# A change to a kernel

A Trainium2 kernel in raw Bass. Each change is traced through the code before it is run; then its result is given, and at the end why.

## The inputs

From the reference program:

~~~python
D_MODEL = 2048
BATCH = 1
SEQ = 256
DEPTH = 1
BRANCH_W = D_MODEL // 2
N_BRANCHES = 3
CONV_A_WIDTH = 31
ATT_PATTERNS = ((128, 1), (512, 4), (2048, 16))
ATT_GROUPS = len(ATT_PATTERNS)
ATT_HEADS = 8
ATT_HEAD_DIM = BRANCH_W // ATT_HEADS
ATT_W = ATT_GROUPS * ATT_HEADS * ATT_HEAD_DIM
ATT_BLOCK = 128
CONV_C_WIDTH = 3
OFF_Q = 2 * BRANCH_W
OFF_K = OFF_Q + ATT_W
OFF_V = OFF_K + ATT_W
OFF_C = OFF_V + ATT_W
OFF_G = OFF_C + 3 * BRANCH_W
N_IN = OFF_G + N_BRANCHES * D_MODEL
MOE_EXPERTS = 64
MOE_TOPK = 8
MOE_GROUPS = 8
MOE_TOPK_GROUPS = 4
MOE_FFN = D_MODEL // 8
MOE_SHARED_FFN = MOE_FFN
MOE_ROUTED_SCALE = 2.5
MOE_BLOCK = 128
LN_EPS = 1e-5
NEG_INF = -1e30
kernel_name = "hybrid_gated_conformer_dilated_shortconv_moe"
_drawn_inputs = setup_inputs
def setup_inputs(seed: int = 0) -> dict:
    key = jax.random.key(seed)
    ks = jax.random.split(key, 21)
    L, D, F = DEPTH, D_MODEL, MOE_FFN
    beta = (8.0 * DEPTH) ** -0.25
    def nrm(k, shape, scale):
        return jax.random.normal(k, shape, jnp.float32) * scale
    return {
        "x": nrm(ks[0], (BATCH, SEQ, D), 1.0),
        "w_in": nrm(ks[1], (L, D, N_IN), D ** -0.5),
        "conv_a_w": nrm(ks[2], (L, CONV_A_WIDTH, BRANCH_W), CONV_A_WIDTH ** -0.5),
        "conv_a_b": nrm(ks[3], (L, BRANCH_W), 0.01),
        "ln_a_g": 1.0 + nrm(ks[4], (L, BRANCH_W), 0.01),
        "ln_a_b": nrm(ks[5], (L, BRANCH_W), 0.01),
        "conv_c_w": nrm(ks[6], (L, CONV_C_WIDTH, BRANCH_W), CONV_C_WIDTH ** -0.5),
        "w_branch": nrm(ks[7], (L, N_BRANCHES, BRANCH_W, D), BRANCH_W ** -0.5),
        "w_out": nrm(ks[8], (L, D, D), D ** -0.5 * beta),
        "ln1_g": 1.0 + nrm(ks[9], (L, D), 0.01),
        "ln1_b": nrm(ks[10], (L, D), 0.01),
        "router_w": nrm(ks[11], (L, D, MOE_EXPERTS), D ** -0.5),
        "router_bias": nrm(ks[12], (L, MOE_EXPERTS), 0.01),
        "w_gate": nrm(ks[13], (L, MOE_EXPERTS, D, F), D ** -0.5),
        "w_up": nrm(ks[14], (L, MOE_EXPERTS, D, F), D ** -0.5),
        "w_down": nrm(ks[15], (L, MOE_EXPERTS, F, D), F ** -0.5 * beta),
        "ws_gate": nrm(ks[16], (L, D, MOE_SHARED_FFN), D ** -0.5),
        "ws_up": nrm(ks[17], (L, D, MOE_SHARED_FFN), D ** -0.5),
        "ws_down": nrm(ks[18], (L, MOE_SHARED_FFN, D), MOE_SHARED_FFN ** -0.5 * beta),
        "ln2_g": 1.0 + nrm(ks[19], (L, D), 0.01),
        "ln2_b": nrm(ks[20], (L, D), 0.01),
    }
def setup_inputs(seed=0):
    import zlib
    import numpy as np
    out = dict(_drawn_inputs(seed))
    spreads = {}
    factors = {'conv_a_b': 3.419, 'ln_a_g': 4.488, 'ln_a_b': 10.77, 'ln2_g': 33.893, 'ln2_b': 33.377}
    for name, (base, spread) in spreads.items():
        noise = np.random.default_rng([zlib.crc32(name.encode()), seed]).standard_normal(out[name].shape)
        drawn = base * np.exp(spread * noise) if base else spread * noise
        out[name] = __import__('jax').numpy.asarray(drawn.astype(out[name].dtype))
    for name, factor in factors.items():
        out[name] = (out[name] * factor).astype(out[name].dtype)
    return out
~~~

## The kernel

This version passes the check below. Parts that the changes do not touch are left out, as marked.

~~~python
from contextlib import ExitStack
import concourse.bass as bass
from concourse import mybir
P = 128
F32 = mybir.dt.float32
F32R = mybir.dt.float32r
I32 = mybir.dt.int32
U32 = mybir.dt.uint32
ACT = mybir.ActivationFunctionType
ALU = mybir.AluOpType
AX_X = mybir.AxisListType.X
KB = 1024
N_GROUPS_ATT = 3
# ... lines 14 to 25 left out
class Unit:
    def __init__(self, base, length, i, j):
        self.n = base + length * i + j
        self.ring = j % 4
        self.bank = j % 2
        self.half = j % 2
        self.raw = (j // 2) % 2
        self.raw_count = base // 4 + (length // 4) * i + j // 4 + 1
        self.bank_count = base // 2 + (length // 2) * i + j // 2
        self.first = isinstance(i, int) and base + length * i + j < 4
        self.first_bank = isinstance(i, int) and base + length * i + j < 2
class ExpertUnit:
    def __init__(self, first, q, c, j):
        self.n = 24 * q + c
        self.ring = c % 4
        self.loads = 6 * q + (c - first) // 4 + 1
        self.j = j
def build(nc, x, w_in, conv_a_w, conv_a_b, ln_a_g, ln_a_b, conv_c_w, w_branch, w_out, ln1_g, ln1_b,
# ... lines 44 to 46 left out
    TOK = x.shape[1]
# ... lines 48 to 50 left out
    CT = C // P
    TAPS_A = conv_a_w.shape[1]
    TAPS_C = conv_c_w.shape[1]
    HEADS = CT
    ATT_W = N_GROUPS_ATT * C
# ... lines 56 to 58 left out
    E = w_gate.shape[1]
# ... lines 60 to 68 left out
    HALF = HEADS // 2
# ... lines 70 to 72 left out
    with ctx:
        base0 = -(-nc.sbuf_base // 32) * 32
        def at(name, shape, dt, kb):
            return nc.alloc_sbuf_tensor_at(name, shape, dt, offset=base0 + int(kb * KB))
# ... lines 77 to 87 left out
        q_k = at("q_k", [P, 2 * N_GROUPS_ATT, HALF, TOK], F32, 128)
        q_t, k_t = q_k[:, 0:N_GROUPS_ATT, :, :], q_k[:, N_GROUPS_ATT:, :, :]
        v_rows = at("v_rows", [P, N_GROUPS_ATT, HALF, TT, P], F32, 152)
        merged = at("merged", [P, KT, TOK], F32, 128)
        branch_hi = at("branch_hi", [P, CT, TOK], F32R, 144)
        branch_lo = at("branch_lo", [P, CT, TOK], F32R, 152)
        a_mean = at("a_mean", [P, TOK], F32, 160)
        a_rstd = at("a_rstd", [P, TOK], F32, 161)
        branch = at("branch", [P, 3, CT, TOK], F32, 164)
        att_p = [at(f"att_p{r}", [P, N_GROUPS_ATT * 2 * P], F32, 180 + 3 * r) for r in range(2)]
# ... lines 98 to 104 stand in the diff
        gates = at("gates", [P, CT, TOK], F32, 197)
        zeros = at("zeros", [P, 512], F32, 186)
        par = at("par", [P, CT, N_PAR], F32, 205)
        ident = at("ident", [P, P], F32, 206.25)
        ones = at("ones", [P, P], F32, 206.75)
        tiny = at("tiny", [P, 64], F32, 207.25)
        jobs = at("jobs", [P, 1], I32, 207.59375)
        neg_max = [tiny[:, r:r + 1] for r in range(2)]
# ... lines 113 to 157 left out
        masked = at("masked", [P, TT, E], F32, 197.5)
# ... lines 159 to 171 left out
        stats = at("stats", [P, TT, 4, 6], F32, 204.625)
        before = at("before", [P, P], F32, 205)
        my_row = at("my_row", [P, TT, TOPK], F32, 206)
        my_idx = at("my_idx", [P, TT, TOPK], U32, 206.0625)
        my_w = at("my_w", [P, TT, TOPK], F32, 206.125)
        ps_proj = [nc.alloc_psum_tensor(f"ps_proj{r}", [P, 512], F32) for r in range(2)]
        ps_s = [nc.alloc_psum_tensor(f"ps_s{r}", [P, 1024], F32) for r in range(2)]
# ... lines 179 to 184 stand in the diff
        out2 = out[0]
        w_in_v = w_in[0].rearrange("(t p) c -> p t c", p=P)
        w_branch_v = w_branch[0].rearrange("n (t p) c -> p (n t) c", p=P)
        w_out_v = w_out[0].rearrange("(t p) c -> p t c", p=P)
        gate_v = w_gate[0].rearrange("e (p t) f -> e p (t f)", p=P)
        up_v = w_up[0].rearrange("e (p t) f -> e p (t f)", p=P)
        down_v = w_down[0].rearrange("e (t p) c -> e p t c", p=P)
# ... lines 192 to 194 left out
        s_x, s_par, s_const, s_residue, s_turned, s_xhi, s_xlo = map(sem, (
            "s_x", "s_par", "s_const", "s_residue", "s_turned", "s_xhi", "s_xlo"))
# ... lines 197 to 199 left out
        s_scored, s_masked, s_exp, s_norm, s_pturn, s_pt, s_av, s_att = map(sem, (
            "s_scored", "s_masked", "s_exp", "s_norm", "s_pturn", "s_pt", "s_av", "s_att"))
# ... lines 202 to 210 left out
        s_w = [sem(f"s_w{r}") for r in range(4)]
        s_select, s_gathered, s_xthi, s_xtlo, s_sig, s_hidden, s_hturned, s_hthi, s_htlo, s_y, s_yw = map(sem, (
            "s_select", "s_gathered", "s_xthi", "s_xtlo", "s_sig", "s_hidden", "s_hturned", "s_hthi", "s_htlo",
            "s_y", "s_yw"))
        s_mine, s_ln2p, s_done, s_used, s_turned_par, s_par_t, s_jobs = map(sem, (
            "s_mine", "s_ln2p", "s_done", "s_used", "s_turned_par", "s_par_t", "s_jobs"))
        s_jobsel, s_turning = map(sem, ("s_jobsel", "s_turning"))
# ... lines 218 to 224 stand in the diff
                                ("cb", CT // 4, 4), ("gb", 6, 12), ("out", KT // 4, 4)):
            segs.append(seg(name, n, length, units))
            units += n * length
        at_seg = {s["name"]: s for s in segs}
        BASE_OUT = at_seg["out"]["base"]
        def chunk(name, i, c):
            if name in ("qk0", "v0", "qk1", "v1"):
                first = {"qk": 0, "v0": 6, "v1": 6}[name if name in ("v0", "v1") else "qk"]
                col = OFF_Q + first * C + i * C + int(name[-1]) * (C // 2) + c * 256
            elif name == "aval":
                col = i * 512 + c * 256
            elif name == "agate":
                col = C + i * 512 + c * 256
            elif name in ("cb", "cc", "ch"):
                col = OFF_C + ("cb", "cc", "ch").index(name) * C + i * 512 + c * 256
# ... lines 240 to 248 left out
        def raw_half(u, w):
            if w:
                return raw[u.raw][:, :].rearrange("p (t c) -> p t c", t=CT)[:, :, u.half * 256:u.half * 256 + 256]
            return raw[u.raw][:, :].rearrange("p (t c) -> p t c", t=KT)[:, :, u.half * P:u.half * P + P]
# ... lines 253 to 256 left out
        def pair_out(j):
            if j // 2 == 0:
                return ps_s[0][:, 512 * (j % 2):512 * (j % 2) + 2 * P]
            return ps_proj[j % 2][:, 0:2 * P]
        def stream(eng, per_unit, evacuate, after=lambda name, i, j: None):
            prev = None
            for s in segs:
                def body(i, s=s, prev=prev):
                    for j in range(s["len"]):
                        u = Unit(s["base"], s["len"], i, j)
                        per_unit(s["name"], i, j, u)
                        if j >= 3:
                            evacuate(s["name"], i, j - 3, Unit(s["base"], s["len"], i, j - 3))
                        elif not (isinstance(i, int) and i == 0):
                            jj = s["len"] + j - 3
                            evacuate(s["name"], i - 1, jj, Unit(s["base"], s["len"], i - 1, jj))
                        elif prev is not None:
                            jj = prev["len"] + j - 3
# ... lines 275 to 286 stand in the diff
        JOB = LAST_DOWN + 2
        assert units % 4 == 0
        def expert_unit(q, k, j):
            if isinstance(q, int) and q == 0 and k == 0:
                return ExpertUnit(units, 0, FIRST + j, j)
            return ExpertUnit(units, q, FIRST - 2 + 6 * k + j, j)
        def experts_stream(eng, per_unit, event):
# ... lines 294 to 296 left out
            def body(q, before):
                todo = before + [(q, k, j) for k, j in steps(q)]
                for at_unit in range(len(before), len(todo)):
                    qq, k, j = todo[at_unit]
                    per_unit(qq, k, expert_unit(qq, k, j))
                    if at_unit >= 3:
                        qq, k, j = todo[at_unit - 3]
                        event(qq, k, expert_unit(qq, k, j))
            tail = steps(1)[-3:]
            body(0, [])
            with eng.Fori(1, QUADS - 1) as q:
                body(q, [(q - 1, k, j) for k, j in tail])
            body(QUADS - 1, [(QUADS - 2, k, j) for k, j in tail])
# ... lines 310 to 312 left out
        def evacuated(eng, name):
            for r in range(2):
                eng.wait_ge(s_ev[r], at_seg[name]["base"] // 2)
        def layer_norm_rows(eng, g, b, n):
# ... lines 317 to 319 left out
            eng.wait_ge(s_dve, dve_done(8))
            for tt in range(TT):
                nc.vector.bn_aggr(mean_var[:, tt, :], stats[:, tt, :, :]).then_inc(s_dve, 1)
            eng.wait_ge(s_dve, dve_done(2))
            nc.vector.tensor_scalar(var_eps, mean_var[:, :, 1], LN_EPS, None, ALU.add).then_inc(s_var, 1)
            eng.wait_ge(s_std, n + 1)
            nc.vector.reciprocal(rstd, std).then_inc(s_dve, 1)
            eng.wait_ge(s_dve, dve_done(1))
            for tt in range(TT):
                nc.vector.tensor_scalar(acc[:, tt, :], acc[:, tt, :], mean_var[:, tt, 0:1], rstd[:, tt:tt + 1],
                                        ALU.subtract, ALU.mult).then_inc(s_dve, 1)
                eng.wait_ge(s_dve, dve_done(1))
                if tt == 0:
                    eng.wait_ge(s_ln2p if n else s_lnp, 32)
# ... lines 334 to 343 left out
        def _(sp):
            for s in segs:
                def body(i, s=s):
                    for c in range(s["len"] // 2):
                        u = Unit(s["base"], s["len"], i, 2 * c)
                        if not u.first:
                            sp.wait_ge(s_lo, u.n - 2)
                        if s["name"] == "gb" and c >= 4:
                            dst = raw[u.raw][:, :].rearrange("p (t c) -> p t c", t=CT)
                        else:
                            dst = raw[u.raw][:, :].rearrange("p (t c) -> p t c", t=KT)
                        sp.dma_start(dst, chunk(s["name"], i, c)).then_inc(s_raw[u.raw], 16)
                body(0)
                with sp.Fori(1, s["n"]) as i:
                    body(i)
# ... lines 359 to 374 left out
            with sp.Fori(0, MAX_JOBS // 4) as i:
# ... lines 376 to 387 left out
        def _(pool):
            pool.memset(ident[:, :], 0.0).then_inc(s_pool, 1)
            pool.memset(ones[:, :], 1.0).then_inc(s_const, 1)
            pool.wait_ge(s_pool, pool_done(1))
            pool.affine_select(out=ident[:, :], in_=ident[:, :], compare_op=ALU.not_equal, fill=1.0, base=0,
                               pattern=[[-1, P]], channel_multiplier=1).then_inc(s_const, 1)
            pool.iota(dist[:, :], pattern=[[-1, 2 * P]], base=P, channel_multiplier=1).then_inc(s_const, 1)
            pool.memset(a_pad[:, :, 0:TAPS_A - 1], 0.0).then_inc(s_const, 1)
            pool.wait_ge(s_residue, 3)
            for g in range(N_GROUPS_ATT):
                m = mask[:, g, :, :].rearrange("p a b -> p (a b)")
                pool.affine_select(out=m, in_=m, compare_op=ALU.is_ge, fill=MASKED, base=P,
# ... lines 400 to 402 left out
            pool.affine_select(out=m, in_=m, compare_op=ALU.is_ge, fill=MASKED, base=0,
                               pattern=[[1, 2 * P]], channel_multiplier=-1).then_inc(s_const, 1)
# ... lines 405 to 407 left out
                pool.wait_ge(s_mm, 2 * n + 1)
                row = E * SLOTS + n * P
                pool.dma_start(y_dram[row:row + P, :].rearrange("p (b c) -> p b c", c=512),
                               zeros[:, :].unsqueeze(1).to_broadcast([P, D // 512, 512])).then_inc(s_cleared, 16)
            for j in range(CT):
                pool.wait_ge(s_asig, j + 1)
                row = a_pad[:, j, TAPS_A - 1:]
# ... lines 415 to 421 stand in the diff
                w = 4 * i + k
                pool.wait_ge(s_gated, w + 1)
                if not (isinstance(w, int) and w == 0):
                    pool.wait_ge(s_added, w)
                m = merged[:, bass.ds((i % 2) * CT + 2 * k, 2), :]
                pool.tensor_tensor(m, m, gated[k % 2][:, :, :], ALU.add).then_inc(s_added, 1)
            for k in range(4):
                add_branch(0, k)
            with pool.Fori(1, 6) as i:
# ... lines 431 to 438 left out
            pool.iota(iota_slot[:, :], pattern=[[1, TOK]], base=0, channel_multiplier=0,
                      allow_small_or_imprecise_dtypes=True).then_inc(s_tab, 1)
            pool.iota(row_base[:, :], pattern=[[SLOTS, E]], base=1, channel_multiplier=0,
                      allow_small_or_imprecise_dtypes=True).then_inc(s_tab, 1)
            pool.iota(tok_no, pattern=[[P, TT]], base=0, channel_multiplier=1,
# ... lines 444 to 446 left out
            pool.affine_select(out=before[:, :], in_=before[:, :], compare_op=ALU.is_ge, fill=0.0, base=-1,
# ... lines 448 to 456 left out
            with pool.Fori(0, E) as e:
# ... lines 458 to 462 left out
            with pool.Fori(0, MAX_JOBS) as i:
# ... lines 464 to 480 left out
        def _(act):
# ... lines 482 to 486 left out
            for n in range(8):
                act.wait_ge(s_turned, n + 1)
                tt, t = n // 4, n % 4 * 4
                nc.scalar.activation(x_hi[:, t:t + 4, tt * P:(tt + 1) * P],
                                     turn_ring[n % 2].rearrange("p (t c) -> p t c", t=4), ACT.Copy).then_inc(s_xhi, 1)
            def split(name, i, j, u):
                if u.half == 0:
                    act.wait_ge(s_raw[u.raw], 16 * u.raw_count)
                if not u.first:
                    act.wait_ge(s_mm, u.n - 3)
                w = wide(name, j)
                nc.scalar.activation(tiles(w_hi, u, w), raw_half(u, w), ACT.Copy).then_inc(s_hi, 1)
            def evacuate(name, i, j, u):
                if name in ("ch", "cb", "out") or wide(name, j):
# ... lines 501 to 503 left out
                if name in ("qk0", "qk1"):
                    both = q_k[:, bass.ds(i, 1), j, :]
                    ins = nc.scalar.activation(both.rearrange("p a c -> p (a c)"), ps, ACT.Copy)
                elif name in ("v0", "v1"):
                    m = j // 2 * 2
                    dst = v_rows[:, bass.ds(i, 1), m:m + 2, j % 2, :].rearrange("p a h c -> p (a h) c")
                    ins = nc.scalar.activation(dst, pair_out(j).rearrange("p (h c) -> p h c", h=2), ACT.Copy)
                elif name == "aval":
                    dst = a_pad[:, bass.ds(4 * i + j, 1), TAPS_A - 1:].rearrange("p a c -> p (a c)")
                    if j == 0 and isinstance(i, int):
                        act.wait_ge(s_const, 4)
                    ins = nc.scalar.activation(dst, ps, ACT.Copy)
                elif name == "agate":
# ... lines 517 to 524 left out
                elif name == "cc":
                    if j == 0 and isinstance(i, int):
                        act.wait_ge(s_const, 6)
                    dst = c_pad[:, bass.ds(4 * i + j, 1), TAPS_C - 1:].rearrange("p a c -> p (a c)")
                    ins = nc.scalar.activation(dst, ps, ACT.Copy)
                else:
                    if j == 0 and not (isinstance(i, int) and i == 0):
                        act.wait_ge(s_gated, 4 * i)
                    elif j == 0:
# ... lines 534 to 568 stand in the diff
                if first and last and name == "cb":
                    act.wait_ge(s_avar, 1)
                    nc.scalar.activation(a_rstd[:, :], a_mean[:, :], ACT.Sqrt).then_inc(s_astd, 1)
                    act.wait_ge(s_anorm, 1)
                    for c in range(CT):
                        nc.scalar.activation(branch[:, 0, c, :], branch[:, 0, c, :], ACT.Silu,
                                             scale=par[:, c, TAPS_A + 1:TAPS_A + 2],
                                             bias=par[:, c, TAPS_A + 2:TAPS_A + 3]).then_inc(s_aout, 1)
                if name == "gb" and j == 6:
                    if first:
                        act.wait_ge(s_aout, CT)
                        evacuated(act, "gb")
                    nc.scalar.activation(branch_hi[:, :, :],
                                         branch[:, bass.ds(i // 2, 1), :, :].rearrange("p n t c -> p (n t) c"),
                                         ACT.Copy).then_inc(s_brhi, 1)
                if name == "out" and first and j == 2:
                    act.wait_ge(s_added, 24)
                    for c in range(4):
                        nc.scalar.activation(merged_hi[:, 4 * c:4 * c + 4, :], merged[:, 4 * c:4 * c + 4, :],
                                             ACT.Copy).then_inc(s_mhi, 1)
            stream(act, split, evacuate, after)
            def expert_split(u):
                act.wait_ge(s_w[u.ring], 16 * u.loads)
                act.wait_ge(s_mm, u.n - 3)
                nc.scalar.activation(w_hi[:, u.ring, :], exp_raw[u.ring][:, :], ACT.Copy).then_inc(s_hi, 1)
            def take_gathered(g):
                for t in range(KT // 2):
                    act.wait_ge(s_gathered, KT * g + 2 * t + 1)
                    nc.scalar.activation(xt_hi[:, 2 * t:2 * t + 2, :].rearrange("p a c -> p (a c)"),
                                         gathered[2 * t % 3], ACT.Copy).then_inc(s_xthi, 1)
# ... lines 599 to 609 left out
            for tt in range(TT):
                act.wait_ge(s_ln, tt + 1)
                nc.scalar.activation(h_hi[:, tt, :].rearrange("p (t q) -> p t q", t=KT),
                                     acc[:, tt, :].rearrange("p (q t) -> p t q", t=KT), ACT.Copy).then_inc(s_hhi, 1)
# ... lines 614 to 616 left out
            nc.scalar.activation(scores[:, :, :], ps_s[1][:, 0:TT * E].rearrange("p (a e) -> p a e", a=TT),
# ... lines 618 to 623 left out
            nc.scalar.activation(sh_ht_hi[:, :, :], turn_ring[0].rearrange("p (f c) -> p f c", f=FT),
                                 ACT.Copy).then_inc(s_shthi, 1)
            def take_hidden(e, r):
                act.wait_ge(s_hturned, e + 2)
                nc.scalar.activation(ht_hi[r][:, :, :], turn_ring[0][:, 0:FT * SLOTS].rearrange("p (f c) -> p f c", f=FT),
                                     ACT.Copy).then_inc(s_hthi, 1)
            def take_rows(e, n):
# ... lines 631 to 633 left out
                for half in range(2):
                    nc.scalar.activation(y_rows[:, half * 1024:(half + 1) * 1024], down_out[half][0:SLOTS, :],
                                         ACT.Copy).then_inc(s_y, 1)
# ... lines 637 to 654 left out
            with act.Fori(0, MAX_JOBS // 4) as i:
# ... lines 656 to 669 left out
        def _(dve):
            dve.wait_ge(s_const, 4)
# ... lines 672 to 679 left out
            for r in range(2):
                dve.wait_ge(s_turned_par, r + 1)
                nc.vector.tensor_copy(par[:, 4 * r:4 * r + 4, :],
                                      ps_s[1][:, r * 512:r * 512 + 4 * N_PAR].rearrange("p (a b) -> p a b", b=N_PAR)
# ... lines 684 to 695 left out
                                        ALU.subtract).then_inc(s_lo, 1)
            def evacuate(name, i, j, u):
                if not (name in ("ch", "cb", "out") or wide(name, j)):
                    return
                dve.wait_ge(s_mm, u.n + 1)
                if name == "ch":
                    n = 4 * i + j
# ... lines 703 to 708 stand in the diff
                    dve.wait_ge(s_ev[u.bank], u.bank_count + 1)
                    y = branch[:, 2, bass.ds(n, 1), :].rearrange("p a c -> p (a c)")
                    for k in range(TAPS_C):
                        v = c_pad[:, bass.ds(n, 1), k:k + TOK].rearrange("p a c -> p (a c)")
                        w = par[:, bass.ds(n, 1), TAPS_A + 3 + k:TAPS_A + 4 + k].rearrange("p a c -> p (a c)")
                        if k == 0:
                            ins = nc.vector.tensor_scalar(y, v, w, None, ALU.mult)
# ... lines 716 to 719 left out
                elif name == "cb":
                    y = branch[:, 2, bass.ds(4 * i + j, 1), :].rearrange("p a c -> p (a c)")
# ... lines 722 to 728 left out
                else:
                    k = j - 8
                    w = 4 * i + k
                    if not (isinstance(w, int) and w < 2):
                        dve.wait_ge(s_added, w - 1)
                    if k == 0:
                        dve.wait_ge(s_ev[0], u.bank_count)
                        dve.wait_ge(s_ev[1], u.bank_count)
                    nc.vector.tensor_tensor(gated[k % 2][:, :, :].rearrange("p a c -> p (a c)"), ps_proj[u.bank][:, :],
                                            gates[:, 2 * k:2 * k + 2, :].rearrange("p a c -> p (a c)"),
# ... lines 739 to 747 stand in the diff
                    p = att_p[r][:, 0:3 * kt * P].rearrange("p (g k) -> p g k", g=N_GROUPS_ATT)
                    m = mask[:, :, 2 - kt:2, :].rearrange("p g a b -> p g (a b)")
                    nc.vector.tensor_tensor_reduce(p, ps_s[r][:, 0:3 * kt * P].rearrange("p (g k) -> p g k", g=N_GROUPS_ATT),
# ... lines 751 to 763 stand in the diff
                    nc.vector.tensor_scalar(att_p[r][:, 0:3 * kt * P], att_p[r][:, 0:3 * kt * P], row_rcp[r], None,
                                            ALU.mult).then_inc(s_norm, 1)
            def conv_tap(tap, const):
                if const and tap == 0:
                    dve.wait_ge(s_glu, CT)
                    dve.wait_ge(s_par_t, 2)
                else:
                    dve.wait_ge(s_conv, CT * tap)
                for c in range(CT):
                    v = a_pad[:, c, bass.ds(tap, TOK)]
                    w = par[:, c, bass.ds(tap, 1)]
                    y = branch[:, 0, c, :]
                    if const and tap == 0:
                        ins = nc.vector.tensor_scalar(y, v, w, par[:, c, TAPS_A:TAPS_A + 1], ALU.mult, ALU.add)
                    else:
                        ins = nc.vector.scalar_tensor_tensor(out=y, in0=v, scalar=w, in1=y, op0=ALU.mult, op1=ALU.add)
# ... lines 780 to 795 stand in the diff
                    dve.wait_ge(s_dve, dve_done(1))
                    nc.vector.tensor_tensor(branch[:, 0, :, :], branch[:, 0, :, :],
                                            a_mean[:, :].unsqueeze(1).to_broadcast([P, CT, TOK]),
                                            ALU.subtract).then_inc(s_acent, 1)
                if first and j == 3 and name == "cb":
                    dve.wait_ge(s_asum, 2)
                    nc.vector.tensor_scalar(a_mean[:, :], ps_s[0][:, 512:512 + TOK], 1.0 / C, LN_EPS, ALU.mult,
# ... lines 803 to 806 left out
                    nc.vector.tensor_tensor(branch[:, 0, :, :], branch[:, 0, :, :],
                                            a_mean[:, :].unsqueeze(1).to_broadcast([P, CT, TOK]),
                                            ALU.mult).then_inc(s_anorm, 1)
                if name == "gb" and j == 6:
                    dve.wait_ge(s_brhi, i + 1)
                    nc.vector.tensor_tensor(branch_lo[:, :, :],
                                            branch[:, bass.ds(i // 2, 1), :, :].rearrange("p n t c -> p (n t) c"),
                                            branch_hi[:, :, :].bitcast(F32), ALU.subtract).then_inc(s_brlo, 1)
                if name == "out" and first and j == 2:
# ... lines 816 to 881 left out
            step(nc.vector.tensor_tensor(by_group(masked), by_group(choice), spread(group_in), ALU.mult))
            step(nc.vector.tensor_tensor(by_group(masked), by_group(masked), spread(group_out), ALU.add))
            batch(nc.vector.max(best[:, tt, :], masked[:, tt, :]) for tt in range(TT))
            batch(nc.vector.match_replace(left[:, tt, :], best[:, tt, :], masked[:, tt, :], CHOSEN) for tt in range(TT))
# ... lines 886 to 889 left out
            step(nc.vector.tensor_tensor(slot_of[:, :, :], slot_of[:, :, :],
                                         ps_s[1][:, 512:512 + TT * E].rearrange("p (a e) -> p a e", a=TT), ALU.add))
            nc.vector.tensor_copy(count_of[:, :], ps_s[1][:, 512 + TT * E:512 + (TT + 1) * E]).then_inc(s_counted, 1)
# ... lines 893 to 909 left out
            for tt in range(TT):
                dve.wait_ge(s_shd, tt + 1)
                for half in range(2):
                    cols = acc[:, tt, half * 1024:(half + 1) * 1024]
                    nc.vector.scalar_tensor_tensor(out=cols, in0=cols, scalar=ALPHA, in1=down_out[half][:, :],
                                                   op0=ALU.mult, op1=ALU.add).then_inc(s_shacc, 1)
            def outputs_of_tokens():
# ... lines 917 to 943 left out
                step(nc.vector.tensor_scalar(masked[:, :, :], slot_of[:, :, :], float(SLOTS), None, ALU.is_ge))
                step(nc.vector.tensor_tensor(masked[:, :, :], masked[:, :, :],
# ... lines 946 to 948 left out
                step(nc.vector.tensor_tensor(row_of[:, :, :], row_of[:, :, :], masked[:, :, :], ALU.add))
# ... lines 950 to 961 left out
            def event(q, k, u):
                e = 4 * q + k
                first = isinstance(q, int) and q == 0
# ... lines 965 to 974 left out
                if u.j == 4 and k == 2 and first:
# ... lines 976 to 979 left out
            with dve.Fori(0, MAX_JOBS // 4) as i:
                with dve.If(n_jobs > 4 * i):
                    for k in range(4):
                        e = dve.value_load(job_expert[0:1, bass.ds(4 * i + k, 1)], min_val=0, max_val=E - 1)
                        first = dve.value_load(job_first[0:1, bass.ds(4 * i + k, 1)], min_val=0,
                                               max_val=(BLOCKS - 1) * SLOTS)
                        for tt in range(TT):
                            ins = nc.vector.tensor_scalar(select[:, tt, k * SLOTS:(k + 1) * SLOTS],
                                                          iota_slot[:, bass.ds(first, SLOTS)],
# ... lines 989 to 1010 left out
        def _(pe):
            pe.wait_ge(s_const, 2)
            pe.wait_ge(s_par, 16 * 5)
            for r in range(2):
                for c in range(4):
                    ins = pe.transpose(ps_s[1][:, r * 512 + c * N_PAR:r * 512 + (c + 1) * N_PAR],
                                       par_rows[:, (4 * r + c) * P:(4 * r + c + 1) * P], ident[0:N_PAR, 0:N_PAR])
                ins.then_inc(s_turned_par, 1)
            def turn_tokens(rows, first, seen, seen_base):
                for n in range(8):
# ... lines 1021 to 1023 left out
                    for k in range(4):
                        ins = pe.transpose(turn_ring[n % 2][:, k * P:(k + 1) * P],
                                           rows[:, tt, (t + k) * P:(t + k + 1) * P], ident[:, :])
# ... lines 1027 to 1030 left out
            def multiply(name, i, j, u):
                if by_pair(name) and j % 2 == 0:
                    return
                pe.wait_ge(s_lo, u.n + 1)
                if by_pair(name):
                    for r in range(2):
                        pe.wait_ge(s_ev[r], u.bank_count - 1)
                elif not u.first_bank:
                    pe.wait_ge(s_ev[u.bank], u.bank_count)
                w = wide(name, j)
                hi, lo = tiles(w_hi, u, w), tiles(w_lo, u, w)
                ps = ps_proj[u.bank]
                if w:
                    if j == 8:
                        pe.wait_ge(s_brlo, i + 1)
                    for half in range(2):
                        n = 0
                        for t in range(CT):
                            for a, b in ((hi, branch_hi), (hi, branch_lo), (lo, branch_hi)):
                                ins = pe.matmul(ps[:, half * TOK:(half + 1) * TOK], a[:, t, half * P:(half + 1) * P],
                                                b[:, t, :], start=(n == 0), stop=(n == 3 * CT - 1))
                                n += 1
                elif by_pair(name):
                    hi, lo = (a[:, u.ring - 1:u.ring + 1, :].rearrange("p r (t c) -> p r t c", t=KT) for a in (w_hi, w_lo))
                    m_hi, m_lo = (merged_hi, merged_lo) if name == "out" else (x_hi, x_lo)
                    if name == "out" and j == 1 and isinstance(i, int):
                        pe.wait_ge(s_mlo, 4)
                    for tt in range(TT):
                        n = 0
                        for t in range(KT):
                            for a, b in ((m_hi, hi), (m_hi, lo), (m_lo, hi)):
                                ins = pe.matmul(pair_out(j - 1 + tt), a[:, t, tt * P:(tt + 1) * P], b[:, :, t, :],
                                                start=(n == 0), stop=(n == 3 * KT - 1))
                                n += 1
                    ins.then_inc(s_mm, 2)
                    return
                else:
                    n = 0
                    for t in range(KT):
                        for a, b in ((hi, x_hi), (hi, x_lo), (lo, x_hi)):
# ... lines 1071 to 1127 stand in the diff
                    for r, h in enumerate((h_hi, h_lo)):
                        m = 2 * t + r
                        if m >= 3:
                            pe.wait_ge(s_xtlo if (m - 3) % 2 else s_xthi, KT // 2 * g + (m - 3) // 2 + 1)
                        for a in range(2):
                            for tt in range(TT):
                                c = (2 * t + a) * P
# ... lines 1135 to 1159 left out
            for tt in range(TT):
                for t in range(KT):
                    for x in (xt_hi, xt_lo):
                        ins = pe.matmul(ps_s[1][:, tt * E:(tt + 1) * E], x[:, t, tt * P:(tt + 1) * P].bitcast(F32),
# ... lines 1164 to 1169 left out
            count = lambda k: ps_s[1][:, 512 + k * E:512 + (k + 1) * E]
# ... lines 1171 to 1176 left out
            for f in range(FT):
                for tt in range(TT):
                    ins = pe.transpose(turn_ring[0][:, f * TOK + tt * P:f * TOK + (tt + 1) * P],
                                       hidden[tt][:, f * P:(f + 1) * P], ident[:, :])
# ... lines 1181 to 1198 left out
            def turn_hidden(e, r):
# ... lines 1200 to 1203 left out
                for f in range(FT):
                    ins = pe.transpose(turn_ring[0][:, f * SLOTS:(f + 1) * SLOTS], hidden[r][0:SLOTS, f * P:(f + 1) * P],
                                       ident[0:SLOTS, 0:SLOTS])
# ... lines 1207 to 1243 left out
            with pe.Fori(0, MAX_JOBS // 4) as i:
# ... lines 1245 to 1282 left out
~~~

## The check

Each version is built for the chip and then run in the instruction-level simulator with its race detector on. The run must end, and the outputs must be finite and agree with the reference within bounds. A version can fail by a data race, a semaphore race, a deadlock, NaN or inf, wrong values, a read of memory that it has not written, or a refusal by the build. The simulator fills memory that was never written with NaN and refuses most reads of bytes that still belong to an earlier tile.

## Change 1, to the kernel above

~~~diff
--- before.py
+++ after.py
@@ -98,7 +98,7 @@
         a_pad = at("a_pad", [P, CT, TAPS_A - 1 + TOK], F32, 188)
         c_pad = at("c_pad", [P, CT, TAPS_C - 1 + TOK], F32, 188)
         gated = [at(f"gated{r}", [P, 2, TOK], F32, 188 + 2 * r) for r in range(2)]
-        p_t = at("p_t", [P, 2 * N_GROUPS_ATT, P], F32, 197)
+        p_t = [at("p_t0", [P, N_GROUPS_ATT, P], F32, 203), at("p_t1", [P, 2 * N_GROUPS_ATT, P], F32, 197)]
         mask = at("mask", [P, N_GROUPS_ATT, 2, P], F32, 200)
         a_sig = [at(f"a_sig{r}", [P, TOK], F32, 203 + r) for r in range(2)]
         a_sq = at("a_sq", [P, CT, TOK], F32, 197)
@@ -179,6 +179,8 @@
         ps_t = nc.alloc_psum_tensor("ps_t", [P, 1024], F32)
         turn_ring = [ps_s[0][:, 0:512], ps_s[0][:, 512:1024]]
         down_out = [ps_s[1], ps_t]
+        turned_p = [ps_s[0][:, 512:1024], ps_t[:, 0:768]]
+        attended = [ps_t[:, 768:768 + P], ps_t[:, 768 + P:768 + 2 * P]]
         gathered = [ps_s[0][:, 0:512], ps_s[0][:, 512:1024], ps_proj[0][:, :]]
         y_dram = nc.dram_tensor("y_dram", ((E + MAX_JOBS) * SLOTS, D), F32, kind="Internal").ap()
         x2 = x[0]
@@ -218,7 +220,7 @@
         s_got = [sem(f"s_got{r}") for r in range(N_GATHER)]
         s_pool, s_dve, s_zeros, s_cleared = map(sem, ("s_pool", "s_dve", "s_zeros", "s_cleared"))
         def seg(name, n, length, base):
-            return {"name": name, "n": n, "len": length, "base": base}
+            return {"name": name, "n": n, "len": length, "base": base, "unroll": name in ("aval", "cc")}
         segs, units = [], 0
         for name, n, length in (("qk0", 6, 4), ("v0", 3, 4), ("aval", CT // 4, 4), ("agate", CT // 4, 4),
                                 ("qk1", 6, 4), ("v1", 3, 4), ("cc", CT // 4, 4), ("ch", CT // 4, 4),
@@ -275,12 +277,15 @@
                             evacuate(prev["name"], prev["n"] - 1, jj, Unit(prev["base"], prev["len"], prev["n"] - 1, jj))
                         after(s["name"], i, j)
                 body(0)
-                with eng.Fori(1, s["n"]) as i:
-                    body(i)
+                if s["unroll"]:
+                    for i in range(1, s["n"]):
+                        body(i)
+                else:
+                    with eng.Fori(1, s["n"]) as i:
+                        body(i)
                 prev = s
             for j in range(prev["len"] - 3, prev["len"]):
                 evacuate(prev["name"], prev["n"] - 1, j, Unit(prev["base"], prev["len"], prev["n"] - 1, j))
-        JOBS = 2 * HALF
         SHARED = units
         FIRST = SHARED + 6
         LAST_DOWN = FIRST + 4 + 6 * (E - 1)
@@ -415,7 +420,7 @@
                 pool.tensor_tensor(row, row, a_sig[j % 2][:, :], ALU.mult).then_inc(s_glu, 1)
             pool.wait_ge(s_conv, CT * TAPS_A)
             pool.memset(c_pad[:, :, 0:TAPS_C - 1], 0.0).then_inc(s_const, 1)
-            pool.wait_ge(s_att, 2 * JOBS)
+            pool.wait_ge(s_att, 4 * HALF)
             pool.memset(merged[:, :, :], 0.0).then_inc(s_pool, 1)
             pool.wait_ge(s_pool, pool_done(1))
             def add_branch(i, k):
@@ -534,35 +539,41 @@
                         act.wait_ge(s_aout, CT)
                     ins = nc.scalar.activation(gates[:, j, :], ps, ACT.Sigmoid)
                 ins.then_inc(s_ev[u.bank], 1)
-            def attention(half):
-                def exps(job):
-                    r, w = job % 2, N_GROUPS_ATT * P * (job % 2 + 1)
-                    n = JOBS * half + job
+            def exps(half, head):
+                for r in range(2):
+                    n = 2 * (HALF * half + head) + r
+                    w = N_GROUPS_ATT * P * (r + 1)
                     act.wait_ge(s_masked, n + 1)
                     nc.scalar.activation(att_p[r][:, 0:w], att_p[r][:, 0:w], ACT.Exp, bias=neg_max[r],
                                          accum_out=row_sum[r]).then_inc(s_exp, 1)
-                exps(0)
-                for job in range(JOBS):
-                    n = JOBS * half + job
-                    kt = job % 2 + 1
-                    if job + 1 < JOBS:
-                        exps(job + 1)
+            def take_probs(half, head):
+                for r in range(2):
+                    n = 2 * (HALF * half + head) + r
                     act.wait_ge(s_pturn, n + 1)
-                    if n >= 1:
-                        act.wait_ge(s_av, n)
-                    nc.scalar.activation(p_t[:, 0:3 * kt, :],
-                                         ps_t[:, 0:3 * kt * P].rearrange("p (a b) -> p a b", b=P),
+                    if HALF * half + head:
+                        act.wait_ge(s_av, HALF * half + head)
+                    nc.scalar.activation(p_t[r][:, :, :],
+                                         turned_p[r][:, 0:3 * (r + 1) * P].rearrange("p (a b) -> p a b", b=P),
                                          ACT.Copy).then_inc(s_pt, 1)
-                    act.wait_ge(s_av, n + 1)
-                    nc.scalar.activation(branch[:, 1, HALF * half + job // 2, (job % 2) * P:(job % 2 + 1) * P],
-                                         ps_t[:, 768:768 + P], ACT.Copy).then_inc(s_att, 1)
+            def take_values(half, head):
+                act.wait_ge(s_av, HALF * half + head + 1)
+                for r in range(2):
+                    nc.scalar.activation(branch[:, 1, HALF * half + head, r * P:(r + 1) * P], attended[r],
+                                         ACT.Copy).then_inc(s_att, 1)
+            def attend(half, w):
+                if 7 <= w < 7 + HALF:
+                    take_values(half, w - 7)
+                if 6 <= w < 6 + HALF:
+                    take_probs(half, w - 6)
+                if 5 <= w < 5 + HALF:
+                    exps(half, w - 5)
             def after(name, i, j):
                 first = isinstance(i, int) and i == 0
                 last = j == 3
-                if first and last and name == "aval":
-                    attention(0)
-                if first and last and name == "cc":
-                    attention(1)
+                if name in ("aval", "cc"):
+                    attend(int(name == "cc"), 4 * i + j)
+                if name in ("agate", "ch") and first:
+                    attend(int(name == "ch"), 8 + j)
                 if first and last and name == "ch":
                     act.wait_ge(s_acent, 1)
                     nc.scalar.activation(a_sq[:, :, :], branch[:, 0, :, :], ACT.Square).then_inc(s_asq, 1)
@@ -703,6 +714,7 @@
                     if j == 0 and isinstance(i, int):
                         evacuated(dve, "ch")
                         dve.wait_ge(s_const, 6)
+                        dve.wait_ge(s_pturn, 4 * HALF)
                         dve.wait_ge(s_cleared, 16 * (MAX_JOBS // 2))
                     dst = c_pad[:, bass.ds(n, 1), TAPS_C - 1:].rearrange("p a c -> p (a c)")
                     nc.vector.tensor_tensor(dst, ps_proj[u.bank][:, 0:TOK], dst, ALU.mult).then_inc(s_ev[u.bank], 1)
@@ -739,9 +751,11 @@
                                             ALU.mult).then_inc(s_gated, 1)
                     dve.wait_ge(s_gated, w + 1)
                     dve.sem_inc(s_ev[u.bank], 1)
-            def attention(half):
-                def masked(job):
-                    n, r, kt = JOBS * half + job, job % 2, job % 2 + 1
+            def softmax(half, head):
+                for r in range(2):
+                    n, kt = 2 * (HALF * half + head) + r, r + 1
+                    if n == 0:
+                        dve.wait_ge(s_const, 5)
                     dve.wait_ge(s_scored, n + 1)
                     if n >= 2:
                         dve.wait_ge(s_pturn, n - 1)
@@ -751,13 +765,8 @@
                                                    m, SCALE, NEG, ALU.add, ALU.max, row_max[r]).then_inc(s_dve, 1)
                     dve.wait_ge(s_dve, dve_done(1))
                     nc.vector.tensor_scalar(neg_max[r], row_max[r], -1.0, None, ALU.mult).then_inc(s_masked, 1)
-                if half == 0:
-                    dve.wait_ge(s_const, 5)
-                masked(0)
-                for job in range(JOBS):
-                    n, r, kt = JOBS * half + job, job % 2, job % 2 + 1
-                    if job + 1 < JOBS:
-                        masked(job + 1)
+                for r in range(2):
+                    n, kt = 2 * (HALF * half + head) + r, r + 1
                     dve.wait_ge(s_exp, n + 1)
                     nc.vector.reciprocal(row_rcp[r], row_sum[r]).then_inc(s_dve, 1)
                     dve.wait_ge(s_dve, dve_done(1))
@@ -780,16 +789,16 @@
                     ins.then_inc(s_conv, 1)
             def after(name, i, j):
                 first = isinstance(i, int) and i == 0
-                if first and j == 3 and name == "aval":
-                    attention(0)
+                if name in ("aval", "cc") and 5 <= 4 * i + j:
+                    softmax(int(name == "cc"), 4 * i + j - 5)
+                if name in ("agate", "ch") and first and j == 0:
+                    softmax(int(name == "ch"), HALF - 1)
                 if name == "qk1" and (j == 3 or not first):
                     conv_tap(4 * i + j - 3, first)
                 if name == "v1" and first:
                     conv_tap(21 + j, False)
                 if name == "v1" and not first and j < 3:
                     conv_tap(25 + 3 * (i - 1) + j, False)
-                if first and j == 3 and name == "cc":
-                    attention(1)
                 if first and j == 3 and name == "ch":
                     dve.wait_ge(s_asum, 1)
                     nc.vector.tensor_scalar(a_mean[:, :], ps_s[0][:, 0:TOK], 1.0 / C, None, ALU.mult).then_inc(s_dve, 1)
@@ -1071,57 +1080,67 @@
                             ins = pe.matmul(ps[:, 0:TOK], a[:, t, :], b[:, t, :], start=(n == 0), stop=(n == 3 * KT - 1))
                             n += 1
                 ins.then_inc(s_mm, 1)
-            def attention(half):
-                def score(job):
-                    n, r, kt, head = JOBS * half + job, job % 2, job % 2 + 1, job // 2
+            def scores_of(half, head):
+                for kt in (1, 2):
+                    n = 2 * (HALF * half + head) + kt - 1
                     if n >= 2:
                         pe.wait_ge(s_masked, n - 1)
                     for g in range(N_GROUPS_ATT):
-                        ins = pe.matmul(ps_s[r][:, g * kt * P:(g + 1) * kt * P],
+                        ins = pe.matmul(ps_s[kt - 1][:, g * kt * P:(g + 1) * kt * P],
                                         q_t[:, g, head, (kt - 1) * P:kt * P], k_t[:, g, head, 0:kt * P],
                                         start=True, stop=True)
                     ins.then_inc(s_scored, 1)
-                evacuated(pe, "aval" if half == 0 else "cc")
-                score(0)
-                for job in range(JOBS):
-                    n, r, kt, head = JOBS * half + job, job % 2, job % 2 + 1, job // 2
-                    if job + 1 < JOBS:
-                        score(job + 1)
+            def turn_probs(half, head):
+                for kt in (1, 2):
+                    n = 2 * (HALF * half + head) + kt - 1
                     pe.wait_ge(s_norm, n + 1)
-                    if n >= 1:
-                        pe.wait_ge(s_pt, n)
-                        pe.wait_ge(s_att, n)
+                    if n >= 2:
+                        pe.wait_ge(s_pt, n - 1)
+                        pe.wait_ge(s_att, 2 * (HALF * half + head))
                     for m in range(3 * kt):
-                        ins = pe.transpose(ps_t[:, m * P:(m + 1) * P], att_p[r][:, m * P:(m + 1) * P], ident[:, :])
+                        ins = pe.transpose(turned_p[kt - 1][:, m * P:(m + 1) * P], att_p[kt - 1][:, m * P:(m + 1) * P],
+                                           ident[:, :])
                     ins.then_inc(s_pturn, 1)
-                    pe.wait_ge(s_pt, n + 1)
+            def values(half, head):
+                pe.wait_ge(s_pt, 2 * (HALF * half + head) + 2)
+                for kt in (1, 2):
                     for m in range(3 * kt):
-                        ins = pe.matmul(ps_t[:, 768:768 + P], v_rows[:, m // kt, head, m % kt, :], p_t[:, m, :],
+                        ins = pe.matmul(attended[kt - 1], v_rows[:, m // kt, head, m % kt, :], p_t[kt - 1][:, m, :],
                                         start=(m == 0), stop=(m == 3 * kt - 1))
-                    ins.then_inc(s_av, 1)
+                ins.then_inc(s_av, 1)
             def channel_sum(src, col):
                 for c in range(CT):
                     ins = pe.matmul(ps_s[0][:, col:col + TOK], ones[:, :], src[:, c, :], start=(c == 0), stop=(c == CT - 1))
                 ins.then_inc(s_asum, 1)
-            def between(name):
-                if name == "aval":
-                    attention(0)
-                if name == "cc":
-                    attention(1)
-                if name == "ch":
+            def before_unit(name, w):
+                if name in ("aval", "cc"):
+                    half = int(name == "cc")
+                    if 3 <= w < 3 + HALF:
+                        if w == 3:
+                            evacuated(pe, name)
+                        scores_of(half, w - 3)
+                    if 4 <= w < 4 + HALF:
+                        turn_probs(half, w - 4)
+                if name == "ch" and w == 0:
                     pe.wait_ge(s_conv, CT * TAPS_A)
                     channel_sum(branch[:, 0, :, :], 0)
-                if name == "cb":
+                if name == "cb" and w == 0:
                     pe.wait_ge(s_asq, 1)
                     channel_sum(a_sq, 512)
+            def after_unit(name, w):
+                if name in ("aval", "cc") and 4 <= w < 4 + HALF:
+                    values(int(name == "cc"), w - 4)
             for s in segs:
-                for j in range(s["len"]):
-                    if j == 3:
-                        between(s["name"])
-                    multiply(s["name"], 0, j, Unit(s["base"], s["len"], 0, j))
-                with pe.Fori(1, s["n"]) as i:
+                name = s["name"]
+                for i in range(s["n"] if s["unroll"] else 1):
                     for j in range(s["len"]):
-                        multiply(s["name"], i, j, Unit(s["base"], s["len"], i, j))
+                        before_unit(name, 4 * i + j)
+                        multiply(name, i, j, Unit(s["base"], s["len"], i, j))
+                        after_unit(name, 4 * i + j)
+                if not s["unroll"]:
+                    with pe.Fori(1, s["n"]) as i:
+                        for j in range(s["len"]):
+                            multiply(name, i, j, Unit(s["base"], s["len"], i, j))
             def gather_tokens(g, ready, count):
                 pe.wait_ge(ready, count)
                 for t in range(KT // 2):
~~~

### Trace

1. Hunks in order.
 - `p_t` becomes two buffers: `p_t0` at 203 KB (1.5 KB) and `p_t1` at 197 KB (3 KB).
 - `turned_p` and `attended` are new PSUM views on `ps_s[0]` and `ps_t`.
 - `seg` gains `unroll` for aval and cc; the shared stream unrolls them in Python.
 - `JOBS` goes; Pool waits `4 * HALF` on `s_att`.
 - ACT: `attention` is split into `exps`, `take_probs` and `take_values`, staggered over units.
 - DVE: a new `s_pturn` wait in ch; `attention` becomes `softmax` per head.
 - PE: `scores_of`, `turn_probs` and `values` stand around the multiplies; `s_av` now counts heads, not jobs.

2. Sizes. `CT` = 8, so `HALF` = 4; aval and cc have 2 trips of 4, w = 0..7. ACT runs `exps` at w 5..8, `take_probs` at 6..9 and `take_values` at 7..10; w = 8..10 fall in agate or ch, trip 0, through `attend(..., 8 + j)`. DVE runs heads 0..2 at w 5..7 and head 3 at the next segment's j = 0. PE scores at w 3..6; it turns and multiplies values at 4..7. Every head is covered once per half.

3. `p_t0` covers 203–204.5, over `a_sig0` (203–204) and `a_sig1` (204–205). Can an agate Sigmoid write it while PE still reads? The agate evacuation of j = 0 comes at ACT's agate step j = 3. `take_values(0, 3)` came at j = 2 behind `s_av >= 4`, which the last `values` raises. In half 1, `take_probs(1, 0)` needs `s_pturn`, hence `s_norm`, from a DVE that passed `s_glu >= CT` in `conv_tap`; Pool has finished with `a_sig`. Closed both ways.

4. `p_t1` covers 197–200 and `mask` 200–203, with no overlap. `a_sq` and `gates` lie over both. `a_sq` is written at ch j = 3 after `s_acent`, behind DVE's last softmax and ACT's last `s_av >= 8`. That also covers `mask`.

5. `att_p` (180–186) lies under `branch[:, 2]` (180–188), which ch writes from DVE. PE's transposes are its last reader. The new `s_pturn >= 16` equals the total of 2 jobs × 8 heads. ACT's exp was already awaited through `s_exp`.

6. `a_mean` (160) lies in `v_rows` (152–164). DVE writes it after `s_asum`, raised by `channel_sum` at ch w = 0, behind `values(1, 3)` on PE. The Trainium skill's TensorE page states that MATMULs complete in program order, so those reads are done. Pool's memset of `merged` over `q_k` waits for `s_att` 16 = 2 × 8, after every score.

7. PSUM banks. `ps_s[0]` bank 0 holds r = 0 scores (384 columns); bank 1 holds `turned_p[0]`. `ps_t` bank 1 holds both `turned_p[1]` 512:768 and `attended` 768:1024. Can PE transpose there while ACT reads `attended`? The skill's PSUM page makes any two engines in one bank and quadrant a collision, whatever the columns. `turn_probs` for head h waits `s_att >= 2h`, so both copies of the previous head are done. `values` waits `s_pt >= 2h + 2`, so ACT has finished reading `turned_p[1]`. `turned_p[0]` is rewritten after `s_pt >= 2h - 1`, the prior head's r = 0 copy. Both banks are guarded.

8. Accumulation bits: the two `attended` groups share a bank and both use `start`. The first has issued all 3 matmuls before the second starts; cleared bits leave its data. Closed.

9. Earlier users of these banks: v0's `pair_out` writes `ps_s[0]` in both banks. At w = 3 `evacuated(pe, "aval")` waits for all v0 evacuations, the last of which is at ACT's step 2. The cc half has the same wait for v1.

10. Reuse inside a head pair. `scores_of` n waits `s_masked >= n - 1`, so job n − 2 of the same r has been read. DVE rewrites `att_p[r]` after `s_pturn >= n - 1`, the same job. `p_t` is rewritten after `s_av >= ` its global head number, so prior values are done. `row_sum[r]` is rewritten only after `s_masked` of the next head, past the reciprocal. `neg_max[r]` is rewritten after DVE saw `s_exp`.

11. Deadlock? PE at step w scores head w−3 and waits for head w−4's mask, at DVE step w+1. That needs `lo(w+1)`, so `split(w+1)`, which needs multiplies only through w−3. Next, `turn_probs(w-4)` needs its norm: exp at ACT step w+1, before which come evacuation of w−2, values of w−6 and turn of w−5, all behind PE. It also needs `s_att` for head w−5, at ACT step w+2: that step first splits (multiplies through w−2) and evacuates w−1, both done, and `values(w-5)` ran after multiply w−1. Then `values(w-4)` needs `take_probs(w-4)`, later in that same ACT step w+2, with the turn already issued. No cycle for a middle trip.

12. Last trip, w = 7. `turn_probs(3)` needs the norm from DVE agate j = 0, exp from ACT w = 8, and `s_att >= 6` from `take_values(2)` at w = 9. ACT step 9 evacuates aval unit 6, already multiplied. The weight pair for units 8 and 9 loads after `s_lo` reaches its unit number minus 2, long met. `values(3)` gets `s_pt >= 8` at w = 9 after that. In ch, DVE's j = 0 evacuation sits at step 3, after `softmax(1, 3)`, and ACT's last cc evacuation sits at j = 2. No cycle at either tail.

13. Unrolling: i = 1 is an int. `Unit.first` and `first_bank` are false for these bases; `j == 0 and isinstance(i, int)` only repeats satisfied waits (`s_const` 4 or 6). `evacuate(i - 1, ...)` gets int 0, and `first` tests i == 0. SP keeps its own loop with the same counts.

14. `dve_done` is called from `softmax` only where i is a Python int, never in a run-time loop; its definition is left out. `JOBS` has no remaining printed use, though some lines are left out. The transposes, copies and matmuls use legal engines; no output crosses a bank: 6 × 128 transposed, 256-wide scores.

15. Weighing: no fault was met. The riskiest new access is PE's write of `turned_p[1]` beside `attended` in one bank, closed by `pe.wait_ge(s_att, 2 * (HALF * half + head))`; next is `p_t0` over `a_sig`, closed by ACT's `s_av` wait. The forecast is a pass; the remaining doubt lies in left-out lines.

Verdict before the run: it passes the check (chance of passing: 85 in 100).

### Result

The version passed the check.

## Why change 1 passed

A near version failed with a data race:

~~~text
PsumBankConflict: PSUM bank conflict (core 0): PE WRITE(ps_t) and the earlier Activation READ(ps_t) both use PSUM bank 7, partitions 0-31, and nothing orders them: the earlier instruction is Activation instruction #103 and engine PE is only synchronized with Activation instructions through #102.
Prior Instruction I-1526 : ACT Activation wait:S[s_pturn]>=2 out=[dt.float32@p_t1_74_set:[[768, 128], [1, 768]]] in=[dt.float32@ps_t_set:[[1024, 128], [1, 768]], 0, 1, 0] func=ActivationFunctionType.Copy  update:S[s_pt]++1
[cut]
~~~

From that version to this one:

~~~diff
--- before.py
+++ after.py
@@ -562,10 +562,10 @@
                                          ACT.Copy).then_inc(s_att, 1)
             def attend(half, w):
+                if 7 <= w < 7 + HALF:
+                    take_values(half, w - 7)
+                if 6 <= w < 6 + HALF:
+                    take_probs(half, w - 6)
                 if 5 <= w < 5 + HALF:
                     exps(half, w - 5)
-                if 6 <= w < 6 + HALF:
-                    take_probs(half, w - 6)
-                if 7 <= w < 7 + HALF:
-                    take_values(half, w - 7)
             def after(name, i, j):
                 first = isinstance(i, int) and i == 0
@@ -1103,7 +1103,6 @@
                     ins.then_inc(s_pturn, 1)
             def values(half, head):
+                pe.wait_ge(s_pt, 2 * (HALF * half + head) + 2)
                 for kt in (1, 2):
-                    n = 2 * (HALF * half + head) + kt - 1
-                    pe.wait_ge(s_pt, n + 1)
                     for m in range(3 * kt):
                         ins = pe.matmul(attended[kt - 1], v_rows[:, m // kt, head, m % kt, :], p_t[kt - 1][:, m, :],
~~~

The tightest place is bank 7 of `ps_t`. `turned_p[1]` is `ps_t[:, 0:768]`, so its last 256 columns share a bank with both `attended` tiles at 768 and 896. ACT's r = 1 copy in `take_probs` reads all 768 columns while PE's next work in that bank is to write `attended[0]`. The line that keeps them apart is `pe.wait_ge(s_pt, 2 * (HALF * half + head) + 2)`, ahead of every matmul in `values`; in the other direction `s_att` holds the transposes.

The near version waited per job, `pe.wait_ge(s_pt, n + 1)`. For the first head and kt = 1 that is `s_pt` >= 1, met by the r = 0 copy alone. The message fits: the earlier read is I-1526, the 768-column copy into `p_t1` waiting for `s_pturn` >= 2, ACT instruction #103, while PE is synchronised only through #102. The PE instruction is cut; likely it is the first `attended[0]` matmul, which reads `v_rows` and `p_t0`, not `p_t1`, and so has no data dependence on #103.

The deciding rule is bank sharing, whatever the columns: the message applies it, and the Trainium skill's PSUM page states that a PE write and a ScalarE read in one bank and quadrant collide. A chip run was not run.

The trace in hindsight. Step 7 decided it: it placed `turned_p[1]` and `attended` in one bank and closed the PE write with `s_pt >= 2h + 2`, which is the very line the near version lacked. Step 15 named the transposes beside `attended` as riskiest; the run shows the matmul side of the same bank was the one that broke. Step 11 rightly rests on ACT running `take_values` before `take_probs` within a unit. Step 3 leans on the left-out agate evacuation and Step 14 on the left-out `dve_done`; the pass settles both doubts, and those over deadlock, for the simulator only.

To carry over. When an edit packs two PSUM tiles with different readers and writers into one bank, check that each write waits for every other engine's last access to that bank, not just for the data that the write's own operands need.
